# A change to a kernel

A Trainium2 kernel in Tile for eight cores. Each change is traced through the code before it is run; then its result is given, and at the end why.

## The reference

~~~python
import math
import jax, jax.numpy as jnp
from jax import lax
import numpy as np
D_MODEL = 1024
BATCH = 1
SEQ = 512
DEPTH = 2
D_MIX = D_MODEL
CONV_DIM = D_MIX // 2
CONV_GROUPS = 8
CONV_WIDTH = 31
GLA_HEADS = 4
GLA_VAL_DIM = D_MIX // 2
GLA_HEAD_V = GLA_VAL_DIM // GLA_HEADS
GLA_KEY_DIM = GLA_VAL_DIM // 2
GLA_HEAD_K = GLA_KEY_DIM // GLA_HEADS
GATE_RANK = 16
GATE_TAU = 16.0
GLA_CHUNK = 64
IN_COLS = 2 * CONV_DIM + 2 * GLA_KEY_DIM + 2 * GLA_VAL_DIM + GATE_RANK
MEM_LEN = 256
X_HEADS = 4
X_HEAD_DIM = D_MODEL // X_HEADS
D_FF = int(math.ceil(8 * D_MODEL / 3 / 256) * 256)
DEEPNORM_ALPHA = (2 * DEPTH) ** 0.25
DEEPNORM_BETA = (8 * DEPTH) ** -0.25
LN_EPS = 1e-5
kernel_name = "hybrid_conv_gla_deepnorm_trunk"
def layer_norm(x, g, b):
    xf = x.astype(jnp.float32)
    mu = jnp.mean(xf, axis=-1, keepdims=True)
    xc = xf - mu
    var = jnp.mean(xc * xc, axis=-1, keepdims=True)
    return (xc * lax.rsqrt(var + LN_EPS) * g.astype(jnp.float32) + b.astype(jnp.float32)).astype(x.dtype)
def rms_norm(x, g):
    xf = x.astype(jnp.float32)
    ms = jnp.mean(xf * xf, axis=-1, keepdims=True)
    return (xf * lax.rsqrt(ms + LN_EPS) * g.astype(jnp.float32)).astype(x.dtype)
def causal_depthwise_conv(u, w, b):
    c = u.shape[-1]
    y = lax.conv_general_dilated(
        u, w[:, None, :].astype(u.dtype), window_strides=(1,),
        padding=[(w.shape[0] - 1, 0)],
        dimension_numbers=("NWC", "WIO", "NWC"),
        feature_group_count=c)
    return y + b
def gla_chunked(q, k, v, log_a):
    out_dtype = v.dtype
    bsz, t, h, dk = q.shape
    dv = v.shape[-1]
    n = t // GLA_CHUNK
    def to_chunks(z):
        return z.astype(jnp.float32).reshape(bsz, n, GLA_CHUNK, h, z.shape[-1]).transpose(0, 3, 1, 2, 4)
    qc = to_chunks(q) * (dk ** -0.5)
    kc, vc, gc = to_chunks(k), to_chunks(v), to_chunks(log_a)
    bcum = jnp.cumsum(gc, axis=3)
    b_last = bcum[:, :, :, -1:, :]
    qe = qc * jnp.exp(bcum)
    ke = kc * jnp.exp(-bcum)
    kd = kc * jnp.exp(b_last - bcum)
    causal = jnp.tril(jnp.ones((GLA_CHUNK, GLA_CHUNK), dtype=bool))
    att = jnp.einsum("bhncd,bhnsd->bhncs", qe, ke)
    att = jnp.where(causal, att, 0.0)
    o_intra = jnp.einsum("bhncs,bhnse->bhnce", att, vc)
    upd = jnp.einsum("bhncd,bhnce->bhnde", kd, vc)
    decay = jnp.exp(b_last[:, :, :, 0, :])
    def step(state, inp):
        dec, u = inp
        return dec[..., None] * state + u, state
    s0 = jnp.zeros((bsz, h, dk, dv), jnp.float32)
    _, s_prev = lax.scan(step, s0, (jnp.moveaxis(decay, 2, 0), jnp.moveaxis(upd, 2, 0)))
    s_prev = jnp.moveaxis(s_prev, 0, 2)
    o_inter = jnp.einsum("bhncd,bhnde->bhnce", qe, s_prev)
    o = (o_intra + o_inter).transpose(0, 2, 3, 1, 4).reshape(bsz, t, h, dv)
    return o.astype(out_dtype)
def hybrid_mixer(h, w_in, w_a2, b_a, conv_w, conv_b, conv_ln_g, conv_ln_b, gla_norm_g, w_out):
    bsz, t, _ = h.shape
    proj = h @ w_in
    cuts = np.cumsum([CONV_DIM, CONV_DIM, GLA_KEY_DIM, GLA_KEY_DIM, GLA_VAL_DIM, GLA_VAL_DIM]).tolist()
    c_a, c_g, q, k, v, r, a_low = jnp.split(proj, cuts, axis=-1)
    u = c_a * jax.nn.sigmoid(c_g)
    u = causal_depthwise_conv(u, conv_w, conv_b)
    u = jax.nn.silu(layer_norm(u, conv_ln_g, conv_ln_b))
    z = a_low @ w_a2 + b_a
    log_a = jax.nn.log_sigmoid(z.astype(jnp.float32)) / GATE_TAU
    heads = lambda y, d: y.reshape(bsz, t, GLA_HEADS, d)
    o = gla_chunked(heads(q, GLA_HEAD_K), heads(k, GLA_HEAD_K), heads(v, GLA_HEAD_V),
                    heads(log_a, GLA_HEAD_K))
    o = rms_norm(o, gla_norm_g) * jax.nn.silu(heads(r, GLA_HEAD_V))
    o = o.reshape(bsz, t, GLA_VAL_DIM)
    return jnp.concatenate([u, o], axis=-1) @ w_out
def memory_cross_attention(x, mem, w_q, w_kv, w_o):
    bsz, t, _ = x.shape
    q = (x @ w_q).reshape(bsz, t, X_HEADS, X_HEAD_DIM)
    kv = mem @ w_kv
    k, v = jnp.split(kv, 2, axis=-1)
    k = k.reshape(bsz, MEM_LEN, X_HEADS, X_HEAD_DIM)
    v = v.reshape(bsz, MEM_LEN, X_HEADS, X_HEAD_DIM)
    s = jnp.einsum("bthd,bmhd->bhtm", q.astype(jnp.float32), k.astype(jnp.float32)) * (X_HEAD_DIM ** -0.5)
    p = jax.nn.softmax(s, axis=-1).astype(v.dtype)
    o = jnp.einsum("bhtm,bmhd->bthd", p, v).reshape(bsz, t, D_MODEL)
    return o @ w_o
def swiglu(x, w_in, w_out):
    g, u = jnp.split(x @ w_in, 2, axis=-1)
    return (jax.nn.silu(g) * u) @ w_out
def setup_float32(seed: int = 0) -> dict:
    key = jax.random.key(0)
    ks = jax.random.split(key, 24)
    nrm = lambda k, shape, scale: jax.random.normal(k, shape, jnp.float32) * scale
    gain = lambda k, shape: 1.0 + nrm(k, shape, 0.02)
    L = DEPTH
    return {
        "x": nrm(ks[0], (BATCH, SEQ, D_MODEL), 1.0),
        "mem": nrm(ks[1], (BATCH, MEM_LEN, D_MODEL), 1.0),
        "ln0_g": gain(ks[2], (D_MODEL,)),
        "ln0_b": nrm(ks[3], (D_MODEL,), 0.02),
        "w_in": nrm(ks[4], (L, D_MODEL, IN_COLS), D_MODEL ** -0.5),
        "w_a2": nrm(ks[5], (L, GATE_RANK, GLA_KEY_DIM), GATE_RANK ** -0.5),
        "b_a": nrm(ks[6], (L, GLA_KEY_DIM), 0.01),
        "conv_w": nrm(ks[7], (L, CONV_WIDTH, CONV_DIM), CONV_WIDTH ** -0.5),
        "conv_b": nrm(ks[8], (L, CONV_DIM), 0.02),
        "conv_ln_g": gain(ks[9], (L, CONV_DIM)),
        "conv_ln_b": nrm(ks[10], (L, CONV_DIM), 0.02),
        "gla_norm_g": gain(ks[11], (L, GLA_HEAD_V)),
        "w_mix_out": nrm(ks[12], (L, D_MIX, D_MODEL), DEEPNORM_BETA * D_MIX ** -0.5),
        "ln1_g": gain(ks[13], (L, D_MODEL)),
        "ln1_b": nrm(ks[14], (L, D_MODEL), 0.02),
        "w_xq": nrm(ks[15], (L, D_MODEL, D_MODEL), D_MODEL ** -0.5),
        "w_xkv": jnp.concatenate([
            nrm(ks[16], (L, D_MODEL, D_MODEL), D_MODEL ** -0.5),
            nrm(jax.random.fold_in(ks[16], 1), (L, D_MODEL, D_MODEL), DEEPNORM_BETA * D_MODEL ** -0.5)], axis=-1),
        "w_xo": nrm(ks[17], (L, D_MODEL, D_MODEL), DEEPNORM_BETA * D_MODEL ** -0.5),
        "ln2_g": gain(ks[18], (L, D_MODEL)),
        "ln2_b": nrm(ks[19], (L, D_MODEL), 0.02),
        "w_ffn_in": nrm(ks[20], (L, D_MODEL, 2 * D_FF), D_MODEL ** -0.5),
        "w_ffn_out": nrm(ks[21], (L, D_FF, D_MODEL), DEEPNORM_BETA * D_FF ** -0.5),
        "ln3_g": gain(ks[22], (L, D_MODEL)),
        "ln3_b": nrm(ks[23], (L, D_MODEL), 0.02),
    }
def reference_float32(x, mem, ln0_g, ln0_b, w_in, w_a2, b_a, conv_w, conv_b, conv_ln_g, conv_ln_b,
              gla_norm_g, w_mix_out, ln1_g, ln1_b, w_xq, w_xkv, w_xo, ln2_g, ln2_b,
              w_ffn_in, w_ffn_out, ln3_g, ln3_b):
    h = layer_norm(x, ln0_g, ln0_b)
    for l in range(DEPTH):
        mix = hybrid_mixer(h, w_in[l], w_a2[l], b_a[l], conv_w[l], conv_b[l], conv_ln_g[l],
                           conv_ln_b[l], gla_norm_g[l], w_mix_out[l])
        h = layer_norm(DEEPNORM_ALPHA * h + mix, ln1_g[l], ln1_b[l])
        xa = memory_cross_attention(h, mem, w_xq[l], w_xkv[l], w_xo[l])
        h = layer_norm(DEEPNORM_ALPHA * h + xa, ln2_g[l], ln2_b[l])
        ff = swiglu(h, w_ffn_in[l], w_ffn_out[l])
        h = layer_norm(DEEPNORM_ALPHA * h + ff, ln3_g[l], ln3_b[l])
    return h
_drawn_inputs = setup_float32
def setup_float32(seed=0):
    import zlib
    import numpy as np
    out = dict(_drawn_inputs(seed))
    spreads = {}
    factors = {'b_a': 8.0, 'conv_b': 6.678, 'conv_ln_g': 24.45, 'conv_ln_b': 24.628, 'gla_norm_g': 21.96}
    for name, (base, spread) in spreads.items():
        noise = np.random.default_rng([zlib.crc32(name.encode()), seed]).standard_normal(out[name].shape)
        drawn = base * np.exp(spread * noise) if base else spread * noise
        out[name] = __import__('jax').numpy.asarray(drawn.astype(out[name].dtype))
    for name, factor in factors.items():
        out[name] = (out[name] * factor).astype(out[name].dtype)
    return out
def setup_inputs():
    return {k: jnp.asarray(v).astype(jnp.bfloat16) for k, v in setup_float32(0).items()}
def reference(**inputs):
    out = reference_float32(**{k: v.astype(jnp.float32) for k, v in inputs.items()})
    return jax.tree.map(lambda v: v.astype(jnp.bfloat16), out)
~~~

## The kernel

This version passes the check below. Parts that the changes do not touch are left out, as marked.

~~~python
from contextlib import ExitStack
import numpy as np
import concourse.bass as bass
import concourse.tile as tile
from concourse import mybir
BF = mybir.dt.bfloat16
F32 = mybir.dt.float32
AF = mybir.ActivationFunctionType
OP = mybir.AluOpType
AX = mybir.AxisListType
G8 = [list(range(8))]
D = 1024
T = 64
KT = 8
L = 2
ALPHA = float((2 * L) ** 0.25)
EPS = 1e-5
TAPS = 31
HALO = 30
FF = 2816
FS = FF // 8
DEPTH = 3
LNEXP = "natural_log_exp_and_others"
SILU = "silu_and_others"
def input_shard_spec():
    eight = ("core_a", "core_b", "hbm")
    return {
        "x": (None, eight, None),
        "w_ffn_out": (None, eight, None),
        "w_xq": (None, None, ("core_a", "core_b")),
        "w_xo": (None, ("core_a", "core_b"), None),
        "mem": (None, "hbm", None),
    }
def kernel(tc, ins, outs):
    nc = tc.nc
    V, S, P, GP = nc.vector, nc.scalar, nc.tensor, nc.gpsimd
# ... lines 37 to 44 left out
    def after(inst, dep, sync):
        cls = mybir.DependencyClass.Sync if sync else mybir.DependencyClass.NoSync
        tc.add_manual_dep(inst.ins, dep.ins.name, mybir.DependencyInfo(cls, mybir.DependencyReason.DATA),
                          reason="order")
    with (
        tc.sbuf_pool(name="wts", bufs=1) as wp,
        tc.sbuf_pool(name="cst", bufs=1) as cp,
        tc.sbuf_pool(name="act", bufs=1) as ap,
        tc.sbuf_pool(name="tmp", bufs=1) as tp,
        tc.psum_pool(name="ps", bufs=8) as pp,
        ExitStack() as stack,
    ):
        stack.enter_context(tc.manual_schedule(engines={mybir.EngineType.PE, mybir.EngineType.Activation,
                                                        mybir.EngineType.DVE, mybir.EngineType.SP}))
        def ps(dtype=F32):
            n = 512 if dtype == F32 else 1024
            return pp.tile([128, n], dtype, tag="ps", name="ps")
        table, act = S.preload_act_table_set, S.activation
        table(LNEXP)
        ident = cp.tile([128, 128], BF, name="ident")
        V.memset(ident[:], 1.0)
        GP.affine_select(ident[:], ident[:], [[-1, 128]], OP.is_equal, 0.0, base=0, channel_multiplier=1)
        ones_d = cp.tile([128, 128], BF, name="ones_d")
        V.memset(ones_d[:], 1.0 / 1024)
        ident2 = cp.tile([128, 64], BF, name="ident2")
        V.memset(ident2[:], 1.0)
        for r in (slice(0, 64), slice(64, 128)):
            GP.affine_select(ident2[r], ident2[r], [[-1, 64]], OP.is_equal, 0.0, base=0, channel_multiplier=1)
        ones_c = cp.tile([128, 128], BF, name="ones_c")
        V.memset(ones_c[:], 1.0 / 512)
        ones_v = cp.tile([128, 128], BF, name="ones_v")
        V.memset(ones_v[:], 1.0 / 128)
        tri = cp.tile([128, 64], F32, name="tri")
        V.memset(tri[:], 1.0)
        for r in (slice(0, 64), slice(64, 128)):
            GP.affine_select(tri[r], tri[r], [[1, 64]], OP.is_ge, 0.0, base=0, channel_multiplier=-1)
        rst = cp.tile([128, 2, 64], F32, name="rst")
        V.memset(rst[:], 1.0)
        V.memset(rst[:, :, 0:1], 0.0)
        zero8 = cp.tile([128, 8], F32, name="zero8")
        V.memset(zero8[:], 0.0)
        one1 = cp.tile([1, 1], F32, name="one1")
        V.memset(one1[:], 1.0)
        wsrc = cp.tile([128, 512], BF, name="wsrc")
        V.memset(wsrc[:], 0.0)
        def warm(n):
            if n:
                o = ps()
                for i in range(n):
                    P.matmul(o[:], ones_d[:], wsrc[:], start=(i == 0), stop=(i == n - 1))
        halves = cp.tile([128, 2], F32, name="halves")
        V.memset(halves[:, 0:1], -0.5)
        V.memset(halves[:, 1:2], 0.5)
        chain = []
        def load(dst, src, gate_on=None):
            i = nc.sync.dma_start(dst, src)
            if gate_on is not None:
                after(i, gate_on, True)
            if len(chain) >= DEPTH:
                after(i, chain[-DEPTH], True)
            chain.append(i)
        xr = tp.tile([64, D], BF, tag="lnd", name="xr")
        nc.sync.dma_start(xr[:], ins["x"][0])
        voff, gate = {}, {}
        rowsA = cp.tile([20, 128], BF, name="rowsA")
# ... lines 110 to 115 left out
        cwr = cp.tile([62, 512], BF, name="cwr")
        nc.scalar.dma_start(cwr[:], ins["conv_w"][:, :, :].rearrange("l w c -> (l w) c"))
        wa2 = cp.tile([16, 2, 256], BF, name="wa2")
        nc.scalar.dma_start(wa2[:], ins["w_a2"][:, :, :].rearrange("l r d -> r l d"))
        rowsB = cp.tile([122, 128], BF, name="rowsB")
        ltm = cp.tile([128, 16], F32, name="ltm")
        def load_rows():
            r0 = 0
            for nm, n in (("conv_b", 8), ("conv_ln_g", 8), ("conv_ln_b", 8), ("gla_norm_g", 2), ("ln1_g", 16),
                          ("ln1_b", 16), ("ln2_g", 16), ("ln2_b", 16), ("ln3_g", 16), ("ln3_b", 16)):
                nc.sync.dma_start(rowsB[r0:r0 + n, :], ins[nm][:, :].flatten().rearrange("(a b) -> a b", b=128))
                voff[nm] = 20 + r0
                r0 += n
            nc.sync.dma_start(ltm[:], lt_table[bass.ds(pid, 1), :, :].rearrange("o p j -> (o p) j"))
        W = {}
        def tile_once(key, shape, tag):
            if key not in W:
                W[key] = wp.tile(shape, BF, tag=tag, name=tag)
            return W[key]
        def q_w_in(l):
            src = ins["w_in"][l].rearrange("(k p) c -> p k c", p=128)
            for a, b in ((512, 1024), (0, 512), (2048, 2576), (1024, 1536), (1536, 2048)):
                for k in (0, 4):
                    yield lambda a=a, b=b, k=k: (tile_once(("in", l), [128, KT, 2576], "w_in")[:, k:k + 4, a:b],
                                                 src[:, k:k + 4, a:b])
        def q_mx(l):
            src = ins["w_mix_out"][l].rearrange("(k p) c -> p k c", p=128)
            for k in range(0, KT, 2):
                yield lambda k=k: (tile_once(("mx", l), [128, KT, D], "mx")[:, k:k + 2, :], src[:, k:k + 2, :])
        def q_att(l):
            hd = (pid // 2) * 256
            src = ins["w_xkv"][l].rearrange("(k p) c -> p k c", p=128)
            def t():
                a = tile_once(("att", l), [128, 8192], "watt")
                W["kvq", l] = a[:, 0:6144].rearrange("p (s k c) -> p s k c", s=3, k=KT)
                W["wo", l] = a[:, 6144:8192].rearrange("p (d c) -> p d c", d=2)
                return W["kvq", l]
            yield lambda: (t()[:, 0], src[:, :, bass.ds(hd, 256)])
            yield lambda: (t()[:, 1], src[:, :, bass.ds(hd + 1024, 256)])
            yield lambda: (t()[:, 2], ins["w_xq"][l].rearrange("(k p) c -> p k c", p=128))
            yield lambda: (W["wo", l], ins["w_xo"][l].rearrange("(d p) c -> p d c", p=128))
        def q_ffn(l):
            src = ins["w_ffn_in"][l].rearrange("(k p) c -> p k c", p=128)
            for k in range(0, KT, 4):
                for gu in range(2):
                    yield lambda k=k, gu=gu: (tile_once(("fi", l), [128, 2, KT, FS], "wfi")[:, gu, k:k + 4, :],
                                              src[:, k:k + 4, bass.ds(pid * FS + gu * FF, FS)])
            t = lambda: tile_once(("fo", l), [128, 3, D], "wfo")
            yield lambda: (t()[:, 0:2, :], ins["w_ffn_out"][l][0:256, :].rearrange("(k p) c -> p k c", p=128))
            yield lambda: (t()[0:96, 2, :], ins["w_ffn_out"][l][256:352, :])
        queue = [*q_mx(0), *q_ffn(0), *q_att(1), *q_w_in(1), *q_mx(1), *q_ffn(1)]
        def flush(n, gate_on=None):
            for _ in range(n):
                load(*queue.pop(0)(), gate_on)
                gate_on = None
        fr = wp.tile([128, KT * 2576], BF, tag="w_in", name="fr")
        w0 = fr[:, 0:3200].rearrange("p (k c) -> p k c", k=KT)
# ... lines 173 to 180 left out
        memr = ap.tile([128, D], BF, tag="payB", name="memr")
        load(memr[:], ins["mem"][0])
        load_rows()
        prm = cp.tile([128, 142], F32, name="prm")
        prb = cp.tile([128, 142], BF, name="prb")
        cwt = cp.tile([128, 4, 62], BF, name="cwt")
        def pvec(nm, l, n, t=None):
            o = voff[nm] + l * n
            return (prm if t is None else t)[:, o:o + n]
        def ln_stats(y, y2, K, ones):
            st, st2 = ps(), ps()
            for k in range(K):
                P.matmul(st[:, 0:T], ones[:], y[:, k, :], start=(k == 0), stop=(k == K - 1))
            for k in range(K):
                P.matmul(st2[:, 0:T], ones[:], y2[:, k, :], start=(k == 0), stop=(k == K - 1))
            m2 = tp.tile([128, T], F32, tag="m2", name="m2")
            S.activation(m2[:], st[:, 0:T], AF.Square)
            return st, st2, m2
        def power(dst, a, half):
            p, n = a.shape
            GP.tensor_tensor(dst, a, halves[0:p, half:half + 1].broadcast_to([p, n]), OP.pow)
        def ln_var(st2, m2):
            var = tp.tile([128, T], F32, tag="var", name="var")
            V.scalar_tensor_tensor(var[:], st2[:, 0:T], EPS, m2[:], OP.add, OP.subtract)
            return var
        def tok(a, n):
            return a.unsqueeze(1).broadcast_to([128, n, T])
        def feat(a, n):
            return a.unsqueeze(2).broadcast_to([128, n, T])
        def layer_norm(y, y2, g, b, dst, fill):
            st, st2, m2 = ln_stats(y, y2, KT, ones_d)
            warm(fill)
            d = tp.tile([128, KT, T], BF, tag="lnd", name="d")
            V.tensor_tensor(d[:], y, tok(st[:, 0:T], KT), OP.subtract)
            var = ln_var(st2, m2)
            rs = tp.tile([128, T], BF, tag="rsb", name="rs")
            power(rs[:], var[:], 0)
            z = tp.tile([128, KT, T], BF, tag="lnz", name="z")
            V.tensor_tensor(z[:], d[:], feat(g, KT), OP.mult)
            for a in (0, 4):
                V.tensor_tensor(z[:, a:a + 4], z[:, a:a + 4], tok(rs[:], 4), OP.mult)
                gate["ln"] = V.tensor_tensor(dst[:, a:a + 4], z[:, a:a + 4], feat(b[:, a:a + 4], 4), OP.add)
        def residual_sum(mm, h):
            y = tp.tile([128, KT, T], BF, tag="y", name="y")
            y2 = tp.tile([128, KT, T], BF, tag="lny2", name="y2")
            for i, o in enumerate(mm):
                s = slice(4 * i, 4 * i + 4)
                V.scalar_tensor_tensor(y[:, s].rearrange("p k t -> p (k t)"), h[:, s].rearrange("p k t -> p (k t)"),
                                       ALPHA, o, OP.mult, OP.add)
                S.activation(y2[:, s].rearrange("p k t -> p (k t)"), y[:, s].rearrange("p k t -> p (k t)"), AF.Square)
            return y, y2
        def residual_norm(mm, h, nm, l, dst, fill):
            y, y2 = residual_sum(mm, h)
            layer_norm(y[:], y2[:], pvec(nm + "_g", l, 8, prb), pvec(nm + "_b", l, 8, prb), dst[:], fill)
        def proj_T(w, x, kh=((0, 1, 2, 3), (4, 5, 6, 7))):
            o = [ps(), ps()]
            for hi, ks in enumerate(kh):
                for b in range(2):
                    for c in range(4):
                        for k in ks:
                            cc = b * 4 + c
                            P.matmul(o[b][:, c * T:(c + 1) * T], w[:, k, cc * 128:(cc + 1) * 128], x[:, k, :],
                                     start=(hi == 0 and c == 0 and k == ks[0]),
                                     stop=(hi == 1 and c == 3 and k == ks[-1]))
            return [o[0][:, 0:256], o[1][:, 0:256]]
        memT = ap.tile([128, KT, 128], BF, name="memT")
        AB, PAY = {}, {}
        def mem_T():
            mt = ps(BF)
            for k in range(KT):
                P.transpose(mt[:, k * 128:(k + 1) * 128], memr[:, k * 128:(k + 1) * 128], ident[:])
            V.tensor_copy(memT[:], mt[:].rearrange("p (k m) -> p k m", k=KT))
        def make_ab(l):
            w, wo = W["kvq", l], W["wo", l]
            A = ap.tile([128, 8, 9 * 128], BF, tag="A", name="A")
            B = ap.tile([128, 8, D], BF, tag="B", name="B")
            AB[l] = A, B
            payA = ap.tile([128, 9, 128], BF, tag="payA", name="payA")
            payB = ap.tile([128, D], BF, tag="payB", name="payB")
            PAY[l] = payA[:].rearrange("p k m -> p (k m)"), payB[:]
            kvt = tp.tile([128, 4, 128], BF, tag="kvt", name="kvt")
            wqT = tp.tile([128, 2, D], BF, tag="big", name="wqT")
            ag = tp.tile([128, KT, 128], BF, tag="qw", name="ag")
# ... lines 264 to 269 left out
            bb = tp.tile([128, KT], BF, tag="bb", name="bb")
            V.tensor_copy(bb[:], pvec("ln1_b", l, 8))
            g16 = tp.tile([128, KT], F32, tag="g16", name="g16")
            V.tensor_scalar(g16[:], pvec("ln1_g", l, 8), 1.0 / 16, None, OP.mult)
            yield
            o = ps()
# ... lines 276 to 289 left out
            bq = tp.tile([128, 2], BF, tag="bq", name="bq")
# ... lines 291 to 303 left out
            for b in range(2):
                V.tensor_tensor(ag[:, 4 * b:4 * b + 4], ao[b][:].rearrange("p (k m) -> p k m", k=4),
                                g16[:, 4 * b:4 * b + 4].unsqueeze(2).broadcast_to([128, 4, 128]), OP.mult)
            yield
            am = ps()
            for k in range(KT):
                P.matmul(am[:, 0:128], ones_d[:], ag[:, k, :], start=(k == 0), stop=(k == KT - 1))
            for dt in range(2):
                P.matmul(pb[0:1, 128:256], bq[:, dt:dt + 1], kvt[:, dt, :], start=(dt == 0), stop=(dt == 1))
            GP.memset(payA[:, 8, :], 0.0)
            V.tensor_tensor(payA[:, 0:8], ag[:], am[:, 0:128].unsqueeze(1).broadcast_to([128, KT, 128]), OP.subtract)
            S.activation(payA[0:1, 8, :], pb[0:1, 128:256], AF.Copy)
            yield
        def send_ab(l, which, behind):
            dst = AB[l][which]
            with tc.collective(replica_groups=G8, shared_outs=[dst[:]], sems=1, stream="AB"[which]) as cc:
                (recv,) = cc.sems
                cc.remote_dma_broadcast_einops(dst[:], PAY[l][which], remote_sem=recv, repeat="R p f -> S p R f")
                after(cc.last_trigger, behind, False)
                cc.wait_inc(recv, 16, acquire=[dst[:]])
        def mixer(l, h):
            w = W.get(("in", l))
# ... lines 326 to 329 left out
            def cols(o, c0):
                for c in range(4):
                    for k in range(KT):
                        P.matmul(o[:, c * T:(c + 1) * T], w[:, k, c0 + c * 128:c0 + (c + 1) * 128], h[:, k, :],
                                 start=(k == 0), stop=(k == KT - 1))
            aT = tp.tile([16, T], BF, tag="aT", name="aT")
            vv = tp.tile([128, 256], BF, tag="vv", name="vv")
            sc = tp.tile([128, 256], F32, tag="sgc", name="sc")
            ue = tp.tile([128, 4, HALO + T], BF, tag="ue", name="ue")
            pay1 = tp.tile([128, 4, HALO], BF, tag="pay1", name="pay1")
            ga = ap.tile([128, 9, 4 * HALO], BF, tag="ga", name="ga")
            GP.memset(ga[:, 0, :], 0.0)
            b3 = ps()
            zp = ps()
            zs = tp.tile([128, 2, T], F32, tag="zs", name="zs")
            za = tp.tile([128, 2, T], F32, tag="za", name="za")
            gg = tp.tile([128, 2, T], F32, tag="gg", name="gg")
            bc = tp.tile([128, 2, T], F32, tag="bc", name="bc")
            pay2 = tp.tile([128, 130], F32, tag="pay2", name="pay2")
            bl = tp.tile([128, 2], F32, tag="bl", name="bl")
            ee = tp.tile([128, 3, 2, T], F32, tag="ee", name="ee")
            def z_gate():
                V.tensor_copy(aT[:], b3[0:16, 0:T])
                for t in range(2):
                    P.matmul(zp[:, t * T:(t + 1) * T], wa2[:, l, t * 128:(t + 1) * 128], aT[:], start=True, stop=True)
            def conv_in(cg, ca, between):
                act(sc[:], cg, AF.Tanh, scale=0.5)
                between()
                V.scalar_tensor_tensor(pay1[:], c4(sc[:])[:, :, T - HALO:], 1.0, c4(ca)[:, :, T - HALO:], OP.add, OP.mult)
                with tc.collective(replica_groups=G8, shared_outs=[ga[:, 1:9, :]], sems=1) as cc:
                    (recv,) = cc.sems
# ... lines 361 to 363 left out
                    cc.wait_inc(recv, 16, acquire=[ga[:, 1:9, :]])
                V.scalar_tensor_tensor(ue[:, :, HALO:], c4(sc[:]), 1.0, c4(ca), OP.add, OP.mult)
                if l == 0:
                    flush(1, ga_sent)
            def gate1():
                V.tensor_tensor(zs[:], r3(zp[:, 0:128]), feat(pvec("b_a", l, 2), 2), OP.add)
                S.activation(za[:], zs[:], AF.Abs)
                if l > 0:
                    table(LNEXP)
                act(za[:], za[:], AF.Exp, scale=-1.0)
                act(za[:], za[:], AF.Ln, bias=1.0)
            def halo():
                V.tensor_copy(ue[:, :, 0:HALO], ga[:, bass.ds(pid, 1), :].rearrange("p o (c t) -> p (o c) t", c=4))
            def gate2(vcopy):
                V.scalar_tensor_tensor(gg[:], zs[:], 0.0, za[:], OP.min, OP.subtract)
                V.tensor_tensor_scan(flat(bc[:]), flat(rst[:]), flat(gg[:]), 0.0, OP.mult, OP.add)
                V.tensor_scalar(bl[:], bc[:, :, T - 1], 1.0 / 16, None, OP.mult)
                for t in range(2):
                    act(ee[:, 2, t, :], bc[:, t, :], AF.Exp, scale=-1.0 / 16, bias=bl[:, t:t + 1])
                vcopy()
                act(ee[:, 0], bc[:], AF.Exp, scale=1.0 / 16)
                act(ee[:, 1], bc[:], AF.Exp, scale=-1.0 / 16)
                act(pay2[:, 128:130], bl[:], AF.Exp)
                table(SILU)
            if l == 0:
                warm(4)
                for k in range(KT):
                    P.matmul(b3[0:16, 0:T], w0[:, k, 384:400], h[:, k, :], start=(k == 0), stop=(k == KT - 1))
                z_gate()
                gate1()
                mem_T()
                gate2(lambda: None)
                diag_tiles(0)
                build_diag(0, (0, 1), GP)
                build_diag(0, (3,), V)
                yield None
                ab = make_ab(0)
                next(ab)
                next(ab)
                gather_front()
                next(ab)
                conv_in(flat(pjt[:, 4:8, :]), flat(pjt[:, 0:4, :]), lambda: None)
                vp = ps(BF)
                for hd in range(4):
                    t, par = divmod(hd, 2)
                    P.transpose(vp[par2[par], t * 128:(t + 1) * 128], pjt[:, 12 + hd, :], ident[:])
                v_src, r_src = vp[:, 0:256], flat(pjt[:, 16:20, :])
                q_src, k_src = pjt[:, 8:10, :], pjt[:, 10:12, :]
                S.activation(vv[:], v_src, AF.Copy)
            else:
# ... lines 414 to 418 left out
                def between():
                    z_gate()
                    gate1()
                conv_in(bcg[:, 0:256], bca[:, 0:256], between)
                cols(bqk, 1024)
                for k in range(KT):
                    wv = w[:, k, 1536:2048].rearrange("p (a q e) -> p q a e", a=2, q=2)
                    for par in range(2):
                        P.matmul(bv[par2[par], 0:256], h[:, k, :], wv[:, par], start=(k == 0), stop=(k == KT - 1))
                v_src, r_src = bv[:, 0:256], br[:, 0:256]
                q_src, k_src = r3(bqk[:, 0:128]), r3(bqk[:, 128:256])
                gate2(lambda: S.activation(vv[:], v_src, AF.Copy))
            qe = tp.tile([128, 2, T], BF, tag="qe", name="qe")
            ke = tp.tile([128, 2, T], BF, tag="ke", name="ke")
            kd = tp.tile([128, 2, T], BF, tag="kd", name="kd")
# ... lines 434 to 437 left out
            def conv(a, e):
                for i in range(a, e):
                    c, j = divmod(i, TAPS)
                    P.matmul(cv[:, c * T:(c + 1) * T], dgs[l, c][:, j, :], ue[:, c, j:j + T],
                             start=(j == 0), stop=(j == TAPS - 1))
# ... lines 443 to 451 left out
            kt = tp.tile([128, 128], BF, tag="kt", name="kt")
# ... lines 453 to 465 left out
            gs = ap.tile([128, 8, 130], F32, tag="rcv", name="gs")
# ... lines 467 to 469 left out
                sent = cc.last_trigger
                cc.wait_inc(recv, 16, acquire=[gs[:]])
            if l == 0:
                halo()
            am = tp.tile([128, 2, T], BF, tag="am", name="am")
            V.tensor_tensor(am[:], r3(at[:, 0:128]), tri[:].unsqueeze(1).broadcast_to([128, 2, T]), OP.mult)
            rg = tp.tile([128, 256], BF, tag="rg", name="rg")
            if l == 0:
                act(rg[:], r_src, AF.Silu)
                flush(1, sent)
                for _ in ab:
                    pass
                send_ab(0, 0, sent)
                send_ab(0, 1, sent)
                conv(0, 124)
            else:
                send_ab(1, 1, sent)
                flush(6, sent)
                conv(47, 124)
            bm = tp.tile([128, 2, 8], F32, tag="bm", name="bm")
            lt2 = ltm[:, 8:15].unsqueeze(1).broadcast_to([128, 2, 7])
            dd = tp.tile([128, 2, 8], F32, tag="dd", name="dd")
            pr = tp.tile([128, 2, 8], F32, tag="pr", name="pr")
            cy = tp.tile([128, 4, T], BF, tag="cy", name="cy")
            cy2 = tp.tile([128, 4, T], BF, tag="cy2", name="cy2")
            V.memset(dd[:, :, 0:1], 0.0)
            V.scalar_tensor_tensor(dd[:, :, 1:8], gs[:, 7:0:-1, 128:130].rearrange("p j a -> p a j"), -1.0,
                                   lt2, OP.add, OP.mult)
            V.tensor_scalar(dd[:], dd[:], 1.0, None, OP.add)
            for a in range(2):
                V.tensor_tensor_scan(pr[:, a, :], dd[:, a, :], zero8[:], 1.0, OP.mult, OP.add)
            V.tensor_tensor(bm[:], pr[:], ltm[:, 0:8].unsqueeze(1).broadcast_to([128, 2, 8]), OP.mult)
            gy = V.tensor_tensor(cy[:], c4(cv[:, 0:256]), feat(pvec("conv_b", l, 4), 4), OP.add)
            if l == 0:
                flush(6, gy)
            S.activation(cy2[:], cy[:], AF.Square)
            qw = tp.tile([128, 2, 8, T], BF, tag="qw", name="qw")
            def make_qw(t):
                V.tensor_tensor(qw[:, t], tok(qe[:, t, :], 8), feat(bm[:, t, :], 8), OP.mult)
            make_qw(0)
            st, st2, m2 = ln_stats(cy, cy2, 4, ones_c)
            if l > 0:
                cols(br, 2048)
                act(rg[:], r_src, AF.Silu)
            gsb = gs[:, :, 0:128].bitcast(BF)
            oos = [ps(), ps()]
            def inter(t):
                for j in range(9):
                    for par, r in enumerate(par2):
                        sl = oos[par][:, t * T:(t + 1) * T]
                        if j == 0:
                            P.matmul(sl, vv[r, t * 128:(t + 1) * 128], am[r, t, :], start=True, stop=False)
                        else:
                            P.matmul(sl, gsb[r, 8 - j, t * 128:(t + 1) * 128], qw[r, t, j - 1, :],
                                     start=False, stop=(j == 8))
            inter(0)
            cn = tp.tile([128, 4, T], F32, tag="cn", name="cn")
            V.tensor_tensor(cn[:], cy[:], tok(st[:, 0:T], 4), OP.subtract)
            var = ln_var(st2, m2)
            rs = tp.tile([128, T], F32, tag="rs", name="rs")
            power(rs[:], var[:], 0)
            make_qw(1)
            inter(1)
            V.tensor_tensor(cn[:], cn[:], feat(pvec("conv_ln_g", l, 4), 4), OP.mult)
            V.tensor_tensor(cn[:], cn[:], tok(rs[:], 4), OP.mult)
            V.tensor_tensor(cn[:], cn[:], feat(pvec("conv_ln_b", l, 4), 4), OP.add)
            mixT = tp.tile([128, 8, T], BF, tag="mixT", name="mixT")
            o2 = tp.tile([128, 4, T], BF, tag="o2", name="o2")
            for par in range(2):
                S.activation(o2[:, par::2, :], r3(oos[par][:, 0:128]), AF.Square)
            act(mixT[:, 0:4, :], cn[:], AF.Silu)
            table(LNEXP)
            og = tp.tile([128, 4, T], F32, tag="og", name="og")
            for par in range(2):
                V.scalar_tensor_tensor(og[:, par::2, :], r3(oos[par][:, 0:128]), pvec("gla_norm_g", l, 1),
                                       c4(rg[:])[:, par::2, :], OP.mult, OP.mult)
            ms = ps()
            P.matmul(ms[:, 0:256], ones_v[:], flat(o2[:]), start=True, stop=True)
            warm(4)
            lvr = tp.tile([128, 256], F32, tag="lvr", name="lvr")
            V.tensor_scalar(lvr[:], ms[:, 0:256], EPS, None, OP.add)
            power(lvr[:], lvr[:], 0)
            V.tensor_tensor(mixT[:, 4:8, :], og[:], c4(lvr[:]), OP.mult)
            mm = proj_T(W["mx", l], mixT, ((4, 5, 6, 7), (0, 1, 2, 3)))
            yield residual_sum(mm, h)
        def attention(l, y, y2, A, B):
            mx = tp.tile([128, 2], F32, tag="mx", name="mx")
            pe = tp.tile([128, 2, 256], BF, tag="pe", name="pe")
            sm = tp.tile([128, 2], F32, tag="sm", name="sm")
            dr = tp.tile([128, 2, 128], BF, tag="dr", name="dr")
            pT = tp.tile([128, 2, 2, 128], BF, tag="pT", name="pT")
            sc = [ps(), ps()]
            halfs = (slice(0, 64), slice(64, 128))
            def scores(a):
                for k in range(KT):
                    for half in range(2):
                        r = 4 * half + 2 * a
                        P.matmul(sc[a][halfs[half], 0:256], y[:, k, :], A[:, r:r + 2, k * 128:(k + 1) * 128],
                                 start=(k == 0), stop=False)
            scores(0)
            st, st2, m2 = ln_stats(y, y2, KT, ones_d)
            scores(1)
            var = ln_var(st2, m2)
            sd = tp.tile([1, T], BF, tag="sd", name="sd")
            rs = tp.tile([128, T], F32, tag="rs", name="rs")
            power(rs[:], var[:], 0)
            power(sd[:], var[0:1, :], 1)
            d = tp.tile([128, KT, T], F32, tag="lnd", name="d")
            V.tensor_tensor(d[:], y[:], tok(st[:, 0:T], KT), OP.subtract)
            for a in range(2):
                for half in range(2):
                    r = 4 * half + 2 * a
                    P.matmul(sc[a][halfs[half], 0:256], sd[:], A[0:1, r:r + 2, 1024:1152], start=False, stop=True)
            lc = ps()
            for half in range(2):
                P.matmul(lc[halfs[half], 0:1], rs[0:1, :], one1[:], start=True, stop=True)
            warm(6)
            rc = tp.tile([128, 1], F32, tag="rc", name="rc")
            for a in range(2):
                V.tensor_reduce(mx[:, a:a + 1], sc[a][:, 0:256], AX.X, OP.max)
                if a == 0:
                    V.tensor_copy(rc[:], lc[:, 0:1])
                V.tensor_scalar(mx[:, a:a + 1], mx[:, a:a + 1], rc[:], -1.0, OP.mult, OP.mult)
                act(pe[:, a, :], sc[a][:, 0:256], AF.Exp, scale=rc[:], bias=mx[:, a:a + 1], accum_out=sm[:, a:a + 1])
            for a in range(2):
                V.reciprocal(sm[:, a:a + 1], sm[:, a:a + 1])
                V.tensor_scalar(dr[:, a, :], ident[:], sm[:, a:a + 1], None, OP.mult)
                tq = ps()
                for i in range(2):
# ... lines 599 to 601 left out
            h1 = ap.tile([128, KT, T], BF, tag="h1", name="h1")
            V.tensor_tensor(d[:], d[:], feat(pvec("ln1_g", l, 8), KT), OP.mult)
            V.tensor_tensor(d[:], d[:], tok(rs[:], KT), OP.mult)
            V.tensor_tensor(h1[:], d[:], feat(pvec("ln1_b", l, 8), KT), OP.add)
            xo = [ps(), ps()]
            for a in range(2):
                for b in range(2):
                    for c in range(4):
                        for half in range(2):
                            for i in range(2):
                                k = 4 * half + 2 * a + i
                                c0 = (4 * b + c) * 128
                                P.matmul(xo[b][:, c * T:(c + 1) * T], B[:, k, c0:c0 + 128],
                                         pT[:, a, i, halfs[half]], start=(a == 0 and c == 0 and half == 0 and i == 0),
                                         stop=(a == 1 and c == 3 and half == 1 and i == 1))
            h2 = ap.tile([128, KT, T], BF, tag="h2", name="h2")
            residual_norm([xo[0][:, 0:256], xo[1][:, 0:256]], h1, "ln2", l, h2, 10)
            return h2
        HT = ((0, 128), (128, 128), (256, 96))
        def ffn(l, h2, mid, stack2):
            hf = ap.tile([128, 2, 8, 256], BF, tag="hf", name="hf")
# ... lines 623 to 628 left out
            rcv = ap.tile([128, 2, 8, 256], BF, tag="rcv", name="rcv")
# ... lines 630 to 638 left out
            def step():
                if l == 0:
                    i = next(steps, 9)
                    if i < 5:
                        next(mid)
                    if i == 5:
                        cc.remote_dma_broadcast_einops(AB[1][0][:], PAY[1][0], remote_sem=cc.sems[2],
                                                       repeat="R p f -> S p R f")
            hv = hf[:].rearrange("p b r (k t) -> p b r k t", k=4)
            wi, wo = W["fi", l], W["fo", l]
            hidb = tp.tile([128, 4, 512], BF, tag="big", name="hid")
            hid = hidb[:, 0:3]
            for i, (c0, n) in enumerate(HT):
# ... lines 652 to 658 left out
                sg = tp.tile([128, 512], BF, tag="sg", name="sg")
# ... lines 660 to 663 left out
            snd = ap.tile([128, 2, 8, 4, T], BF, tag="hf", name="snd")
# ... lines 665 to 691 left out
            h3 = ap.tile([128, KT, T], BF, tag="h", name="h")
            residual_norm([acc[0][:, 0:256], acc[1][:, 0:256]], h2, "ln3", l, h3, 10 if l + 1 < L else 0)
            return h3
        front = {}
        dgs = {}
        def diag_tiles(l):
            if l == 0:
                hi = fr[:, 10112:10112 + 2 * TAPS * 128]
            else:
                hi = wp.tile([128, 8192], BF, tag="watt", name="dh")[:, 0:2 * TAPS * 128]
            lo = wp.tile([128, 2 * TAPS * 128], BF, tag="dg", name="dg")
            for c in range(4):
                dgs[l, c] = (lo, hi)[c // 2][:, c % 2 * TAPS * 128:(c % 2 + 1) * TAPS * 128].rearrange(
                    "p (j q) -> p j q", j=TAPS)
        def build_diag(l, cs, eng, dep=None):
            for c in cs:
                step = 4 if eng is GP else 8
                for t0 in range(0, TAPS, step):
                    n = min(step, TAPS - t0)
                    dst = dgs[l, c][:, t0:t0 + n, :]
                    src = cwt[:, c, l * TAPS + t0:l * TAPS + t0 + n].unsqueeze(2).broadcast_to([128, n, 128])
                    if eng is GP:
                        i = GP.affine_select(dst, src, [[0, n], [-1, 128]], OP.is_equal, 0.0, base=0,
                                             channel_multiplier=1)
                    else:
                        i = V.tensor_tensor(dst, ident[:].unsqueeze(1).broadcast_to([128, n, 128]), src, OP.mult)
                    if dep is not None:
                        after(i, dep, True)
        pvA = ps(BF)
# ... lines 721 to 723 left out
        warm(4)
        zt = tp.tile([64, D], BF, tag="qw", name="zt")
        sq = tp.tile([128, D], F32, tag="big", name="sq")
        s1 = cp.tile([64, 4], F32, name="s1")
        mu, sq_, nm, rs0 = (s1[:, j:j + 1] for j in range(4))
        S.activation(sq[0:64, :], xr[:], AF.Square, accum_out=sq_)
        V.tensor_scalar(zt[:], xr[:], 1.0 / 1024, 0.0, OP.mult, OP.add, accum_out=mu)
        V.tensor_tensor(nm, mu, mu, OP.mult)
        V.scalar_tensor_tensor(sq_, sq_, 1.0 / 1024, nm, OP.mult, OP.subtract)
        V.tensor_scalar(sq_, sq_, EPS, None, OP.add)
        power(rs0, sq_, 0)
        V.tensor_scalar(zt[:], xr[:], mu, rs0, OP.subtract, OP.mult)
        pvB = ps(BF)
        for c in range(4):
            P.transpose(pvB[:, 62 * c:62 * (c + 1)], cwr[:, c * 128:(c + 1) * 128], ident[0:62, 0:62])
        S.activation(cwt[:].rearrange("p c w -> p (c w)"), pvB[:, 0:248], AF.Copy, scale=0.5)
        h = ap.tile([128, KT, T], BF, tag="h", name="h")
        xt = [ps(BF), ps(BF)]
        for b in range(2):
            for k in range(4):
                P.transpose(xt[b][:, k * T:(k + 1) * T], zt[:, (4 * b + k) * 128:(4 * b + k + 1) * 128], ident[0:64, 0:64])
        for b in range(2):
            sl = slice(4 * b, 4 * b + 4)
            V.tensor_tensor(h[:, sl], xt[b][:, 0:256].rearrange("p (k t) -> p k t", k=4),
                            feat(pvec("ln0_g", 0, 8)[:, sl], 4), OP.mult)
            h0 = V.tensor_tensor(h[:, sl], h[:, sl], feat(pvec("ln0_b", 0, 8, prb)[:, sl], 4), OP.add)
        for i, q in enumerate(q_att(0)):
            load(*q(), h0 if i == 0 else None)
        hg = ap.tile([128, 8, 512], BF, tag="hf", name="hg")
        with tc.collective(replica_groups=G8, shared_outs=[hg[:]], sems=1) as cc:
# ... lines 754 to 772 left out
        rx0 = ap.tile([128, 8, 3 * T], BF, tag="rcv", name="rx0")
        with tc.collective(replica_groups=G8, shared_outs=[rx0[:]], sems=1) as cc:
# ... lines 775 to 778 left out
            cc.wait_inc(recv, 16, acquire=[rx0[:]])
        build_diag(0, (2,), GP, ev0)
        flush(2, rx_sent)
        def gather_front():
            dst = pjt.rearrange("p (q j) t -> p q j t", j=5)
            src = rx0[:].rearrange("p (q e) (j t) -> p q e j t", e=2, j=3)
            V.tensor_copy(dst[:, :, 0:2, :], src[:, :, 0, 0:2, :])
            S.activation(dst[:, :, 3:5, :], src[:, :, 1, 0:2, :], AF.Copy)
            V.tensor_copy(dst[0:64, :, 2, :], src[0:64, :, 0, 2, :])
            V.tensor_copy(dst[64:128, :, 2, :], src[64:128, :, 1, 2, :])
            front["pj"] = pjt
        pvC = ps(BF)
# ... lines 791 to 793 left out
        def finish(g):
            r = None
            for r in g:
                pass
            return r
# ... lines 799 to 810 left out
        fo = ap.tile([128, D], BF, tag="payB", name="fo")
        ff = ap.tile([64, 2, 8, 512], BF, tag="A", name="ff")
# ... lines 813 to 829 left out
~~~

## The check

Each version is built for the chip and then run in the instruction-level simulator with its race detector on. The run must end, and the outputs must be finite and agree with the reference within bounds. A version can fail by a data race, a semaphore race, a deadlock, NaN or inf, wrong values, a read of memory that it has not written, or a refusal by the build. The simulator fills memory that was never written with NaN and refuses most reads of bytes that still belong to an earlier tile. Tile gives a tile its slot at its first write; tiles of one tag take their slots in the order in which the code first writes them, while other ready work may be reordered; a deadlock over slots is found when the kernel is built.

## Change 1, to the kernel above

~~~diff
--- before.py
+++ after.py
@@ -92,9 +92,8 @@
                 o = ps()
                 for i in range(n):
                     P.matmul(o[:], ones_d[:], wsrc[:], start=(i == 0), stop=(i == n - 1))
-        halves = cp.tile([128, 2], F32, name="halves")
-        V.memset(halves[:, 0:1], -0.5)
-        V.memset(halves[:, 1:2], 0.5)
+        epsb = cp.tile([128, 1], F32, name="epsb")
+        V.memset(epsb[:], EPS)
         chain = []
         def load(dst, src, gate_on=None):
             i = nc.sync.dma_start(dst, src)
@@ -196,13 +195,12 @@
             m2 = tp.tile([128, T], F32, tag="m2", name="m2")
             S.activation(m2[:], st[:, 0:T], AF.Square)
             return st, st2, m2
-        def power(dst, a, half):
-            p, n = a.shape
-            GP.tensor_tensor(dst, a, halves[0:p, half:half + 1].broadcast_to([p, n]), OP.pow)
         def ln_var(st2, m2):
             var = tp.tile([128, T], F32, tag="var", name="var")
-            V.scalar_tensor_tensor(var[:], st2[:, 0:T], EPS, m2[:], OP.add, OP.subtract)
-            return var
+            V.tensor_tensor(var[:], st2[:, 0:T], m2[:], OP.subtract)
+            lv = tp.tile([128, T], F32, tag="lv", name="lv")
+            act(lv[:], var[:], AF.Ln, bias=epsb[:])
+            return lv
         def tok(a, n):
             return a.unsqueeze(1).broadcast_to([128, n, T])
         def feat(a, n):
@@ -212,9 +210,9 @@
             warm(fill)
             d = tp.tile([128, KT, T], BF, tag="lnd", name="d")
             V.tensor_tensor(d[:], y, tok(st[:, 0:T], KT), OP.subtract)
-            var = ln_var(st2, m2)
+            lv = ln_var(st2, m2)
             rs = tp.tile([128, T], BF, tag="rsb", name="rs")
-            power(rs[:], var[:], 0)
+            act(rs[:], lv[:], AF.Exp, scale=-0.5)
             z = tp.tile([128, KT, T], BF, tag="lnz", name="z")
             V.tensor_tensor(z[:], d[:], feat(g, KT), OP.mult)
             for a in (0, 4):
@@ -348,6 +346,10 @@
             pay2 = tp.tile([128, 130], F32, tag="pay2", name="pay2")
             bl = tp.tile([128, 2], F32, tag="bl", name="bl")
             ee = tp.tile([128, 3, 2, T], F32, tag="ee", name="ee")
+            def silu_div(dst, x, e):
+                V.tensor_scalar(e, e, 1.0, None, OP.add)
+                V.reciprocal(e, e)
+                V.tensor_tensor(dst, x, e, OP.mult)
             def z_gate():
                 V.tensor_copy(aT[:], b3[0:16, 0:T])
                 for t in range(2):
@@ -384,7 +386,8 @@
                 act(ee[:, 0], bc[:], AF.Exp, scale=1.0 / 16)
                 act(ee[:, 1], bc[:], AF.Exp, scale=-1.0 / 16)
                 act(pay2[:, 128:130], bl[:], AF.Exp)
-                table(SILU)
+                if l == 0:
+                    table(SILU)
             if l == 0:
                 warm(4)
                 for k in range(KT):
@@ -476,6 +479,7 @@
             rg = tp.tile([128, 256], BF, tag="rg", name="rg")
             if l == 0:
                 act(rg[:], r_src, AF.Silu)
+                table(LNEXP)
                 flush(1, sent)
                 for _ in ab:
                     pass
@@ -510,7 +514,9 @@
             st, st2, m2 = ln_stats(cy, cy2, 4, ones_c)
             if l > 0:
                 cols(br, 2048)
-                act(rg[:], r_src, AF.Silu)
+                sr = tp.tile([128, 256], F32, tag="sgr", name="sr")
+                V.tensor_scalar(sr[:], r_src, -40.0, None, OP.max)
+                act(sr[:], sr[:], AF.Exp, scale=-1.0)
             gsb = gs[:, :, 0:128].bitcast(BF)
             oos = [ps(), ps()]
             def inter(t):
@@ -525,9 +531,9 @@
             inter(0)
             cn = tp.tile([128, 4, T], F32, tag="cn", name="cn")
             V.tensor_tensor(cn[:], cy[:], tok(st[:, 0:T], 4), OP.subtract)
-            var = ln_var(st2, m2)
+            lv = ln_var(st2, m2)
             rs = tp.tile([128, T], F32, tag="rs", name="rs")
-            power(rs[:], var[:], 0)
+            act(rs[:], lv[:], AF.Exp, scale=-0.5)
             make_qw(1)
             inter(1)
             V.tensor_tensor(cn[:], cn[:], feat(pvec("conv_ln_g", l, 4), 4), OP.mult)
@@ -537,8 +543,11 @@
             o2 = tp.tile([128, 4, T], BF, tag="o2", name="o2")
             for par in range(2):
                 S.activation(o2[:, par::2, :], r3(oos[par][:, 0:128]), AF.Square)
-            act(mixT[:, 0:4, :], cn[:], AF.Silu)
-            table(LNEXP)
+            sn = tp.tile([128, 4, T], F32, tag="sgc", name="sn")
+            V.tensor_scalar(sn[:], cn[:], -40.0, None, OP.max)
+            act(sn[:], sn[:], AF.Exp, scale=-1.0)
+            if l > 0:
+                silu_div(rg[:], r_src, sr[:])
             og = tp.tile([128, 4, T], F32, tag="og", name="og")
             for par in range(2):
                 V.scalar_tensor_tensor(og[:, par::2, :], r3(oos[par][:, 0:128]), pvec("gla_norm_g", l, 1),
@@ -547,10 +556,11 @@
             P.matmul(ms[:, 0:256], ones_v[:], flat(o2[:]), start=True, stop=True)
             warm(4)
             lvr = tp.tile([128, 256], F32, tag="lvr", name="lvr")
-            V.tensor_scalar(lvr[:], ms[:, 0:256], EPS, None, OP.add)
-            power(lvr[:], lvr[:], 0)
+            act(lvr[:], ms[:, 0:256], AF.Ln, bias=epsb[:])
+            act(lvr[:], lvr[:], AF.Exp, scale=-0.5)
+            silu_div(mixT[:, 0:4, :], cn[:], sn[:])
             V.tensor_tensor(mixT[:, 4:8, :], og[:], c4(lvr[:]), OP.mult)
-            mm = proj_T(W["mx", l], mixT, ((4, 5, 6, 7), (0, 1, 2, 3)))
+            mm = proj_T(W["mx", l], mixT)
             yield residual_sum(mm, h)
         def attention(l, y, y2, A, B):
             mx = tp.tile([128, 2], F32, tag="mx", name="mx")
@@ -569,11 +579,11 @@
             scores(0)
             st, st2, m2 = ln_stats(y, y2, KT, ones_d)
             scores(1)
-            var = ln_var(st2, m2)
+            lv = ln_var(st2, m2)
             sd = tp.tile([1, T], BF, tag="sd", name="sd")
             rs = tp.tile([128, T], F32, tag="rs", name="rs")
-            power(rs[:], var[:], 0)
-            power(sd[:], var[0:1, :], 1)
+            act(sd[:], lv[0:1, :], AF.Exp, scale=0.5)
+            act(rs[:], lv[:], AF.Exp, scale=-0.5)
             d = tp.tile([128, KT, T], F32, tag="lnd", name="d")
             V.tensor_tensor(d[:], y[:], tok(st[:, 0:T], KT), OP.subtract)
             for a in range(2):
@@ -730,8 +740,8 @@
         V.tensor_scalar(zt[:], xr[:], 1.0 / 1024, 0.0, OP.mult, OP.add, accum_out=mu)
         V.tensor_tensor(nm, mu, mu, OP.mult)
         V.scalar_tensor_tensor(sq_, sq_, 1.0 / 1024, nm, OP.mult, OP.subtract)
-        V.tensor_scalar(sq_, sq_, EPS, None, OP.add)
-        power(rs0, sq_, 0)
+        act(sq_, sq_, AF.Ln, bias=epsb[0:64])
+        act(rs0, sq_, AF.Exp, scale=-0.5)
         V.tensor_scalar(zt[:], xr[:], mu, rs0, OP.subtract, OP.mult)
         pvB = ps(BF)
         for c in range(4):
~~~

### Trace

1. The hunks in diff order.
 - `halves` [128,2] gives way to `epsb` [128,1] F32, filled by one DVE memset.
 - `power` goes; `ln_var` makes `var` and a new `lv` (tag "lv", 256 bytes a partition) by an Ln.
 - `layer_norm`: `rs` (tag "rsb") now comes from ScalarE Exp.
 - `silu_div` is defined.
 - `gate2`: `table(SILU)` only for l == 0.
 - l == 0: `table(LNEXP)` after the Silu of `rg`.
 - l > 0: `sr` (tag "sgr", F32 [128,256]) takes a clamp and an Exp instead of the Silu.
 - Conv norm: `rs` by Exp.
 - `sn` (tag "sgc", F32 [128,4,64]), and for l > 0 `silu_div(rg[:], r_src, sr[:])`.
 - `lvr` by Ln and Exp, `silu_div` into `mixT[:, 0:4]`, and the default `kh`.
 - `attention`: `sd`, `rs` by Exp.
 - Layer norm 0: `rs0` by Ln and Exp.

2. `epsb`. The line `V.memset(epsb[:], EPS)` stands before every printed use. It is read as `bias=epsb[:]` on 128 partitions and as `epsb[0:64]` beside `sq_`, which is [64,1]. A [P,1] bias from SBUF is an ordinary ACTIVATE operand. No printed line still names `halves`, `power` or the old `var` result; left-out lines cannot be checked for those names.

3. Does `ln_var` give the same quantity? `var` = st2 - m2, then `lv` = ln(var + 1e-5). Exp with scale -0.5 gives (var + eps)^-0.5, and with 0.5 the square root, which `sd` needs. Before, EPS was added inside the DVE line; the sum is the same. `V.tensor_tensor(var[:], st2[:, 0:T], m2[:], OP.subtract)` has one PSUM input and one SBUF input, which VectorE permits. The variance is of real token data, so the Ln argument is positive exactly where the old pow base was. Ln and Exp err by a few hundred ulp of fp32 at most, far below bf16 rounding.

4. Slots of "lv" and "var", one each. First trip: the mixer of layer 0 writes `lv`, and Exp reads it. Next, attention writes `lv`; `sd` and `rs` read it. Then ln2 writes it, and so on through ln3 of layer 1. Every reader stands in the code before the next writer, on the same ScalarE queue, and Tile adds the wait for release. `lv[0:1, :]` starts at partition 0 and fits `sd` [1,64]. Closed by that order.

5. Do the removed GpSimd instructions carry a wait with them? `power` was plain dataflow under Tile, with no semaphore of its own and no `after` attached. The consumers now depend on the ScalarE writer of the same tile instead.

6. Could the fixed engine order cycle? Mixer, layer 1: PE does st, st2, `cols(br)`, `inter(0)`, `inter(1)`. DVE does `make_qw(0)`, the `sr` clamp, the `cn` subtract, `var`, `make_qw(1)`. ScalarE does the `m2` square, Exp of `sr`, Ln, Exp. The clamp waits for `cols(br)`, which needs only `h` and weights. `inter(1)` waits for `make_qw(1)`, which follows `var`, which needs st2 and m2. Later DVE: `sn` clamp, `silu_div` of `rg`, `og`, the second `silu_div`, `mixT[:, 4:8]`; ScalarE: two o2 squares, Exp of `sn`, Ln, Exp. Each wait points to an earlier line, so program order is a valid order.

7. PSUM: `br` now lives until `silu_div(rg[:], r_src, sr[:])`. Is there a shortage among eight banks? First writes after `br` are `oos[0]` and `oos[1]`, then, beyond the read, `ms`, warm's bank and two for `proj_T`. Around the read the printed live banks are st, st2, br and two of oos at most, with cv already drained by `gy`. br's slot is reused only after its last read. DVE reads br after its final matmul, and two live tiles share no bank. The lifetime extension is harmless.

8. Tag "sgc": `sc` is 256 F32 and `sn` 4 x 64 F32, both 1024 bytes. The last read of `sc` is the `ue` line in `conv_in` (partly left out, but that line is printed). `sn` is first written after `cy`, long after. In layer 1 `sc` is written after layer 0's `silu_div` has read `sn`. Within layer 1 `sr` has its own tag, written by the clamp before Exp.

9. Values of the new silu: x / (1 + e^-x). `conv_ln_g` is near 24, so cn can reach about -100; the clamp at -40 gives e^40 = 2.4e17, finite in F32, and x times 4e-18 is nothing in bf16. For large positive x Exp gives 0 and the quotient is x. `rg` receives r_src from PSUM times `sr` from SBUF, one PSUM input. For l == 0 `rg` is still written by Silu, so `og` has its writer in both layers.

10. Order of halves in `proj_T`: default kh is 0..3 then 4..7. Start is at hi = 0, c = 0, k = 0, stop at hi = 1, c = 3, k = 7. That start clears the bank once; other columns overwrite first, then add. PE simply waits for `mixT[:, 0:4]`, written by the `silu_div` before it.

11. Table sets. Layer 0: SILU for Tanh and Silu, then LNEXP before the Exps. Layer 1 loads LNEXP in `gate1`. After ffn's hidden part, set choice is on left-out lines, and ln3 now needs Ln and Exp there. The Trainium skill says in its ScalarE page that a compiler pass puts a load before each activation that needs one; that makes a mismatch a cost in time, though the preload's own handling is unprinted.

12. Space. Growth is 256 + 1024 bytes. Printed weights: 41216 + 16384 + 16384 + 11264 + 6144 + 15872 = 107264. The "act" pool is about 62832: A 18432, B 16384, hf and rcv 8192 each, the remainder 11632. The temporaries come to about 31000 and constants to about 7000, so near 208000 plus unseen tiles, against 212992 under the Trainium skill's SBUF page (208 KiB usable). Left-out tiles keep the total from being formed; this stays a small open risk.

13. Weighing: dependencies, banks, slots and arithmetic close. The riskiest new access is the late PSUM read of `br` in `silu_div`, closed by only two further bank claims, `oos`, before it. The remaining doubts are the space and the table set after ffn. The forecast is a pass.

Verdict before the run: it passes the check (chance of passing: 83 in 100).

### Result

The version passed the check.

## Why change 1 passed

A near version produced NaN or inf:

~~~text
concourse.bass_interp.WorkerFailure: Worker process crashed during simulation: 1 (exit code 1), 2 (exit code 1), 3 (exit code 1), 4 (exit code 1), 5 (exit code 1), 6 (exit code 1), 7 (exit code 1), 8 (exit code 1)
Worker 1 raised bass_rust.NonfiniteError: dt.float32@cn_735_set:[[256, 128], [1, 256]]_acted has 24 nonfinite elements, 0.0732421875%
(The other workers' errors are in this exception's `raised`, and on stderr.)
~~~

From that version to this one:

~~~diff
--- before.py
+++ after.py
@@ -349,5 +349,6 @@
             def silu_div(dst, x, e):
                 V.tensor_scalar(e, e, 1.0, None, OP.add)
-                V.tensor_tensor(dst, x, e, OP.divide)
+                V.reciprocal(e, e)
+                V.tensor_tensor(dst, x, e, OP.mult)
             def z_gate():
                 V.tensor_copy(aT[:], b3[0:16, 0:T])
@@ -515,5 +516,6 @@
                 cols(br, 2048)
                 sr = tp.tile([128, 256], F32, tag="sgr", name="sr")
-                act(sr[:], r_src, AF.Exp, scale=-1.0)
+                V.tensor_scalar(sr[:], r_src, -40.0, None, OP.max)
+                act(sr[:], sr[:], AF.Exp, scale=-1.0)
             gsb = gs[:, :, 0:128].bitcast(BF)
             oos = [ps(), ps()]
@@ -543,5 +545,6 @@
                 S.activation(o2[:, par::2, :], r3(oos[par][:, 0:128]), AF.Square)
             sn = tp.tile([128, 4, T], F32, tag="sgc", name="sn")
-            act(sn[:], cn[:], AF.Exp, scale=-1.0)
+            V.tensor_scalar(sn[:], cn[:], -40.0, None, OP.max)
+            act(sn[:], sn[:], AF.Exp, scale=-1.0)
             if l > 0:
                 silu_div(rg[:], r_src, sr[:])
~~~

The likeliest break was the new Silu, x / (1 + e^-x), on the conv norm's output. `cn` is a normalised value times `conv_ln_g`, which `setup_float32` scales by 24.45, so it can pass -88.7, beyond which e^-x exceeds F32's largest value, about 3.4e38.

The near version ran `act(sn[:], cn[:], AF.Exp, scale=-1.0)` with no bound. Its message names `dt.float32@cn_735_set` over 128 by 256 with 24 non-finite elements (24 of 32768 is 0.0732%), the shape of `cn`; "acted" points to an activation of it, and this Exp is the only ScalarE instruction of the near version that reads `cn`. The passing version first writes `V.tensor_scalar(sn[:], cn[:], -40.0, None, OP.max)`, so the Exp sees at least -40 and yields at most e^40, about 2.4e17, which is finite. The quotient still uses the unclamped `cn`: at -100 it is about -4e-16, which does not matter. The other lines that differ, the clamp on `sr` and the reciprocal in `silu_div`, do not touch this Exp: `sr` is another tile, and `silu_div` reads `sn` only after it.

The deciding rule is F32's range together with the message that the run stops on a non-finite value.

The remaining changes are mostly dataflow: Ln then Exp by -0.5 gives the same inverse root as the pow, and `sr` and `lv` are written before they are read.

The trace in hindsight. The forecast was right. Step 9 decided it: `cn` near -100, the clamp at -40, e^40 = 2.4e17 finite. That value near -100 was an estimate; the near run shows that some elements did overflow.

Step 12 is false in "temporaries come to about 31000": the printed "tmp" tags add up to about 32600 bytes, so with 107264, 62832 and about 6970 the total is about 209700, not "near 208000". That is still below about 212,800 before unseen tiles, and the build's acceptance settles the space.

Step 11 rested on left-out ffn lines for the table set and step 7 on unseen `ps()` calls; the build's acceptance settles the slots. On a chip, not run.

To carry over. When a sigmoid or Silu is rebuilt from Exp, check the largest exponent that the inputs' scale allows against F32's range, and that a clamp stands before the Exp.
